# A change to a kernel

A Trainium2 kernel in Tile for eight cores. Each change is traced through the code before it is run; then its result is given, and at the end why.

## The inputs

From the reference program:

~~~python
D_MODEL = 1024
BATCH = 1
SEQ = 512
DEPTH = 1
NORM_EPS = 1e-6
RWKV_HEAD = 64
RWKV_HEADS = D_MODEL // RWKV_HEAD
RWKV_DIM = RWKV_HEADS * RWKV_HEAD
DECAY_LORA = 64
ICLR_LORA = 64
GATE_LORA = 160
GN_EPS = 64e-5
RWKV_SPLIT = (RWKV_DIM, RWKV_DIM, RWKV_DIM, DECAY_LORA, ICLR_LORA, GATE_LORA)
RWKV_COLS = sum(RWKV_SPLIT)
NSA_HEAD = 64
NSA_HEADS = D_MODEL // NSA_HEAD
NSA_GROUPS = 4
NSA_HPG = NSA_HEADS // NSA_GROUPS
NSA_KV = NSA_GROUPS * NSA_HEAD
CMP_BLOCK = 32
CMP_STRIDE = 16
CMP_HIDDEN = 128
SLC_BLOCK = 64
N_SELECT = 16
WINDOW = 512
Q_BLOCK = 128
NSA_SPLIT = (NSA_HEADS * NSA_HEAD,) + (NSA_KV,) * 6 + (3 * NSA_HEADS,)
NSA_COLS = sum(NSA_SPLIT)
GATE_COLS = 2 * D_MODEL
IN_COLS = RWKV_COLS + NSA_COLS + GATE_COLS
D_FF = ((8 * D_MODEL // 3 + 255) // 256) * 256
CONV_W = 3
NEG_INF = -1e30
TINY = 1e-30
FORCE = 1e9
kernel_name = "hybrid_rwkv7_nsa_convffn"
~~~

The reference program's inputs, by name, type and shape, before any split over the cores:

~~~text
x: bfloat16 [1, 512, 1024]
norm_mix_pre: bfloat16 [1, 1024]
norm_mix_post: bfloat16 [1, 1024]
norm_ffn_pre: bfloat16 [1, 1024]
norm_ffn_post: bfloat16 [1, 1024]
w_in: bfloat16 [1, 1024, 8016]
rwkv_mu: bfloat16 [1, 3360]
rwkv_w0: bfloat16 [1, 1024]
rwkv_w2: bfloat16 [1, 64, 1024]
rwkv_a0: bfloat16 [1, 1024]
rwkv_a2: bfloat16 [1, 64, 1024]
rwkv_g2: bfloat16 [1, 160, 1024]
rwkv_k_k: bfloat16 [1, 1024]
rwkv_k_a: bfloat16 [1, 1024]
rwkv_r_k: bfloat16 [1, 16, 64]
rwkv_ln_w: bfloat16 [1, 1024]
rwkv_ln_b: bfloat16 [1, 1024]
cmp_pos_k: bfloat16 [1, 32, 64]
cmp_w1_k: bfloat16 [1, 2048, 128]
cmp_w2_k: bfloat16 [1, 128, 64]
cmp_pos_v: bfloat16 [1, 32, 64]
cmp_w1_v: bfloat16 [1, 2048, 128]
cmp_w2_v: bfloat16 [1, 128, 64]
w_branch_rwkv: bfloat16 [1, 1024, 1024]
w_branch_nsa: bfloat16 [1, 1024, 1024]
w_out: bfloat16 [1, 1024, 1024]
ffn_up: bfloat16 [1, 1024, 5632]
ffn_conv_w: bfloat16 [1, 3, 5632]
ffn_conv_b: bfloat16 [1, 5632]
ffn_down: bfloat16 [1, 2816, 1024]
~~~

## The kernel

This version passes the check below. Parts that the changes do not touch are left out, as marked.

~~~python
import numpy as np
import ml_dtypes
import concourse.bass as bass
from concourse import mybir
BF = mybir.dt.bfloat16
F32 = mybir.dt.float32
AF = mybir.ActivationFunctionType
OP = mybir.AluOpType
AX = mybir.AxisListType
GROUPS = [list(range(8))]
P = 128
S = 512
D = 1024
DFF = 2816
RW = 3360
NSA0 = RW
GATE0 = RW + 2608
NCMP = 31
NEG = -1.0e30
DECAY_C = float(np.exp(-0.5) * 0.5)
FT = [(0, 128), (128, 128), (256, 96)]
def input_shard_spec():
# ... lines 23 to 49 left out
    two = lambda m: np.concatenate([m, m], 0)
# ... lines 51 to 91 left out
FIFO = {"sums", "nm", "pbc", "pb", "PT", "osc", "ux", "sl", "st", "p_at", "p_pt", "p_po", "p_z", "p_up"}
class _Tl:
    def __init__(s, shape, dt, make, cls, cap, psum):
        s.shape, s.dt, s.make, s.cls, s.cap, s.psum = list(shape), dt, make, cls, cap, psum
        s.slot, s.obj = 0, None
        s.users, s.acc, s.seq, s.lastpe = [], [], 0, None
    def real(s):
        if s.obj is None:
            s.obj = s.make(s.shape, s.dt, s.slot)
        return s.obj
    def __getitem__(s, idx):
        return _Ap(s, ()).__getitem__(idx)
class _Ap:
    def __init__(s, tl, chain, reg=None, free=0):
        s.tl, s.chain, s.reg, s.free = tl, chain, reg, free
    def __getitem__(s, idx):
        if s.reg is not None:
            return _Ap(s.tl, s.chain + (("__getitem__", (idx,), {}),), s.reg, s.free)
        ix = idx if isinstance(idx, tuple) else (idx,)
        reg, free = [], 1
        for d, n in enumerate(s.tl.shape):
            i = ix[d] if d < len(ix) else slice(None)
            if isinstance(i, slice):
                a, b = i.start or 0, n if i.stop is None else i.stop
            else:
                a, b = i, i + 1
            reg.append((a, b))
            if d:
                free *= b - a
        return _Ap(s.tl, (("__getitem__", (idx,), {}),), tuple(reg), free)
    def _m(s, name, *a, **k):
        return _Ap(s.tl, s.chain + ((name, a, k),), s.reg, s.free)
    def rearrange(s, *a, **k):
        return s._m("rearrange", *a, **k)
    def unsqueeze(s, *a, **k):
        return s._m("unsqueeze", *a, **k)
    def to_broadcast(s, *a, **k):
        return s._m("to_broadcast", *a, **k)
    def real(s):
        r = s.tl.real()
        for name, a, k in s.chain:
            r = getattr(r, name)(*a, **k)
        return r
class _Op:
    __slots__ = ("eng", "emits", "dur", "lat", "preds", "succs", "tls", "prio", "end", "n", "left", "kb", "idx", "name", "kb2", "nm")
class _Sched:
    def brk(s):
        s.cut = True
    def __init__(s):
        s.ops, s.last_sp, s.tags, s.bias, s.cnt, s.cut = [], None, {}, 0.0, {}, False
    def add(s, eng, emit, dur, lat, reads, writes, kb=0, name=""):
        o = s.ops[-1] if s.ops and eng == "PE" and s.ops[-1].eng == "PE" else None
        if o is not None and (s.cut or o.dur > PE_MAX or o.kb is not writes[0].tl):
            o = None
        s.cut = False
        merged = o is not None
        if merged:
            o.emits.append(emit)
            o.dur += dur
        else:
            o = _Op()
            o.eng, o.emits, o.dur, o.lat, o.kb, o.name = eng, [emit], dur, lat, kb, name
            import sys as _s; f=_s._getframe(1)
            while f.f_code.co_name in ("call","add","coll"): f=f.f_back
            o.kb2=f.f_lineno
            o.preds, o.tls, o.idx, o.prio = {}, [], len(s.ops), s.bias
            if eng == "PE":
                o.kb, o.dur = writes[0].tl, dur + PE_SW
        def dep(p, same_ok):
            if p is not o:
                o.preds[p] = max(o.preds.get(p, 0.0), 0.0 if p.eng == eng and (same_ok or eng == "SP") else p.lat)
        for wr, aps in ((False, reads), (True, writes)):
            for ap in aps:
                tl = ap.tl
                if tl not in o.tls:
                    o.tls.append(tl)
                    if not tl.users and tl.cls is None and tl.make.tag is not None:
                        old = s.tags.get(tl.make.tag)
                        if old is not None:
                            for p in old.users:
                                dep(p, False)
                        s.tags[tl.make.tag] = tl
                    if not tl.users and tl.cls in FIFO:
                        tl.seq = s.cnt[tl.cls] = s.cnt.get(tl.cls, 0) + 1
                    tl.users.append(o)
                if tl.psum and wr and eng == "PE":
                    if tl.lastpe is not None:
                        dep(tl.lastpe, True)
                    tl.lastpe = o
                for p, reg, pw in tl.acc:
                    if not (wr or pw):
                        continue
                    if tl.psum and (p.eng == "PE") != (eng == "PE"):
                        hit = True
                    else:
                        hit = all(a < d and c < b for (a, b), (c, d) in zip(reg, ap.reg))
                    if hit:
                        dep(p, eng == "PE")
                if wr:
                    tl.acc = [x for x in tl.acc if not all(c <= a and b <= d for (a, b), (c, d) in zip(x[1], ap.reg))]
                tl.acc.append((o, ap.reg, wr))
        if eng == "SP":
            if s.last_sp is not None:
                o.preds.setdefault(s.last_sp, 0.0)
            s.last_sp = o
        o.n = len(o.preds)
        if not merged:
            s.ops.append(o)
        return o
    def run(s, caps, t0, total):
        ops = s.ops
        for o in ops:
            o.succs, o.end = [], None
        for o in ops:
            for p, l in o.preds.items():
                p.succs.append((o, l))
        for o in reversed(ops):
            m = 0.0
            for q, l in o.succs:
                m = max(m, l + q.prio)
            o.prio += m + o.dur
        engs = {}
        free = {}
        chan = t0
        live, nxt = {}, {}
        slots = {}
        ready = {o: t0 for o in ops}
        for o in ops:
            o.left = o.n
            engs.setdefault(o.eng, [])
            free[o.eng] = t0
            if o.n == 0:
                engs[o.eng].append(o)
        users_left = {}
        for o in ops:
            for tl in o.tls:
                users_left[tl] = users_left.get(tl, 0) + 1
        tl_end = {}
        started = set()
        order = []
        left = len(ops)
        def pool(tl):
            return "PSUM" if tl.psum else tl.cls
        def slot_time(o):
            t = 0.0
            for tl in o.tls:
                if tl.cls is None or tl in started:
                    continue
                if live.get(tl.cls, 0) >= tl.cap or (tl.seq and tl.seq != nxt.get(tl.cls, 0) + 1):
                    return None
                ps = slots.setdefault(pool(tl), [0.0] * (total if tl.psum else tl.cap))
                fr = [x for x in ps if x is not None]
                if not fr:
                    return None
                t = max(t, min(fr))
            return t
        while left:
            best = None
            for e, cand in engs.items():
                fe = free[e]
                starts = []
                for o in cand:
                    st = slot_time(o)
                    if st is None:
                        continue
                    starts.append((max(fe, ready[o], st), o))
                if not starts:
                    continue
                mn = min(x[0] for x in starts)
                st, o = max((x for x in starts if x[0] <= mn + 0.08), key=lambda x: (x[1].prio, -x[1].idx))
                if best is None or st < best[0]:
                    best = (st, o, e)
            if best is None:
                raise RuntimeError("schedule stuck: " + " ".join(c.name for v in engs.values() for c in v[:3]))
            st, o, e = best
            for tl in o.tls:
                if tl.cls is None or tl in started:
                    continue
                ps = slots[pool(tl)]
                cnd = [(x, i) for i, x in enumerate(ps) if x is not None]
                old = [c for c in cnd if c[0] <= st]
                x, i = max(old) if old and not tl.psum else min(cnd)
                ps[i] = None
                tl.slot = i
                live[tl.cls] = live.get(tl.cls, 0) + 1
                nxt[tl.cls] = nxt.get(tl.cls, 0) + 1
                started.add(tl)
            end = st + o.dur
            free[e] = end + (0.0 if e == "PE" else 0.025)
            if o.eng == "SP" and o.kb:
                chan = max(chan, st + 1.2) + o.kb / 180.0
                o.lat = chan + 0.6 - end
            o.end = end
            engs[e].remove(o)
            order.append((st, o))
            left -= 1
            for tl in o.tls:
                users_left[tl] -= 1
                tl_end[tl] = max(tl_end.get(tl, 0.0), end + 0.12)
                if tl.cls is not None and users_left[tl] == 0:
                    slots[pool(tl)][tl.slot] = tl_end[tl]
                    live[tl.cls] -= 1
            for q, l in o.succs:
                ready[q] = max(ready[q], end + (o.lat if o.eng == "SP" and o.kb and q.eng != "SP" else l))
                q.left -= 1
                if q.left == 0:
                    engs[q.eng].append(q)
        return order
class _Mk:
    def __init__(s, pool, name, tag, fmt=None):
        s.pool, s.name, s.tag, s.fmt = pool, name, tag, fmt
    def __call__(s, shape, dt, slot):
        if s.fmt is not None:
            return s.pool.tile(shape, dt, name=f"{s.fmt}{slot}", tag=f"{s.fmt}{slot}")
        return s.pool.tile(shape, dt, name=s.name, tag=s.tag or s.name)
class _Eng:
    def __init__(s, sch, eng, real):
        s.sch, s.eng, s.real = sch, eng, real
    def cost(s, name, a, k, out):
        e = s.eng
        aps = [x for x in list(a) + list(k.values()) if isinstance(x, _Ap)]
        free = out.free if isinstance(out, _Ap) else 128
        small = any(x is not out and x.free == 1 for x in aps)
        if name in ("tensor_reduce", "bn_stats"):
            free = a[1].free
        if e == "PE":
            r = out.reg[0][1] - out.reg[0][0]
            f = 0.25 if r <= 32 else 0.5 if r <= 64 else 1.0
            return max(0.02, free * PE_NS * f)
        bf = all(x.tl.dt == BF and not x.tl.psum for x in aps if x.free > 1)
        if e == "DVE":
            rate = 0.96
            if name == "tensor_tensor_scan":
                rate = 0.48
            elif bf and name == "tensor_tensor":
                rate = 1.92
            elif bf and name in ("tensor_scalar", "tensor_copy"):
                rate = 3.84
            return 0.068 + (0.06 if small else 0.0) + free / rate / 1e3
        if e == "ACT":
            return 0.05 + free / 1200.0 + (0.093 if small else 0.0)
        if e == "POOL":
            if k.get("op") == OP.pow or OP.pow in a:
                return 0.35 + 0.16 * free
            if name == "memset":
                return 0.03 + free * 0.0008
            if name == "tensor_scalar" and not small:
                return 0.1 + free * 0.00095
            return 0.1 + free * (0.0028 if small and out.tl.dt == F32 else 0.002)
        return 0.4
    def __getattr__(s, name):
        def call(*a, **k):
            kb = k.pop("kb", 0)
            out = a[0] if a else k.get("out")
            writes = [x for x in (out, k.get("accum_out")) if isinstance(x, _Ap)]
            reads = [x for x in list(a[1:]) + [v for q, v in k.items() if q not in ("out", "accum_out")] if isinstance(x, _Ap)]
            dur = s.cost(name, a, k, out)
            lat = 0.12
            if name == "dma_start":
                if s.eng == "POOL":
                    dur, lat = 0.45, 4.2 if not sch_late[0] else 8.0
                else:
                    dur, lat = 0.4, 2.3
            def emit():
                f = lambda x: x.real() if isinstance(x, _Ap) else x() if callable(x) else x
                return getattr(s.real, name)(*[f(x) for x in a], **{q: f(v) for q, v in k.items()})
            return s.sch.add(s.eng, emit, dur, lat, reads, writes, kb, name)
        return call
PE_NS = 0.0006
PE_MAX = 0.6
PE_SW = 0.05
sch_late = [0]
T_START = 8.6
BIAS = {'vv': 6.0, 'zg': -16.5, 'y0': 14.0, 'akr': 18.0, 'cmp': 25, 'misc': -30, 'q': -3.0, 'vt2': 38, 'kt': 19.5, 'vt0': -4.0, 'vt1': 40, 'am': -10.5, 'rr': -30, 'vt3': -1.5, 'z': 16.0, 'w': 15.0, 'lv': 21.5, 'mixer1': -2.5, 'final1': -10.5, 'up1': 5.0, 'kr': -29.5, 'lo1': 6.5, 'at0': 5.0, 'at2': 3.5, 'up0': -1.0, 'at1': 1.5, 'y1': 11.0, 'down0': -7.5, 'down1': -17.0, 'final0': -26, 'mixer0': -0.5}
def kernel(tc, ins, outs):
    nc = tc.nc
    sch = _Sched()
    sch_late[0] = 0
    V, A, G, T, SY = (_Eng(sch, e, r) for e, r in (("DVE", nc.vector), ("ACT", nc.scalar), ("POOL", nc.gpsimd), ("PE", nc.tensor), ("SP", nc.sync)))
    out = outs[0]
    big, off, kaug_np, caug_np, qaug_np = _tables()
    d_const = nc.inline_tensor(big, name="d_const")
    d_kaug = nc.inline_tensor(kaug_np, name="d_kaug")
    d_caug = nc.inline_tensor(caug_np, name="d_caug")
    d_qaug = nc.inline_tensor(qaug_np, name="d_qaug")
    NB = big.shape[1]
    ET = mybir.EngineType
    def bc(ap, shape):
        return ap.to_broadcast(shape)
    with (
        tc.sbuf_pool(name="w", bufs=1) as wp_,
        tc.psum_pool(name="pp", bufs=1) as pp_,
        tc.manual_schedule(engines={ET.PE, ET.Pool, ET.DVE, ET.Activation, ET.SP}),
    ):
        def W(shape, dt, name, tag=None):
            return _Tl(shape, dt, _Mk(wp_, name, tag), None, 0, False)
        def R(cls, cap, shape, dt):
            return _Tl(shape, dt, _Mk(wp_, None, None, "r_" + cls), cls, cap, False)
        def PS(cls, shape, dt=F32):
            return _Tl(shape, dt, _Mk(pp_, None, None, "ps"), "p_" + cls, CAPS[cls], True)
        CAPS = dict(ht=6, pj=3, sm=2, lv=3, at=3, pt=2, po=2, z=2, tl=4, up=3)
        def mixt():
            return R("uu", 3, [P, S], F32)
        x_sb = W([P, 4, D], BF, "x_sb", "t0")
        x0 = ins["x"]
        cst = W([P, NB], BF, "cst")
        gm8 = W([8, P], BF, "gm8")
        for i in range(2):
            SY.dma_start(out=x_sb[:, i, :], in_=x0[0, i * 128:(i + 1) * 128, :], kb=150)
        SY.dma_start(out=cst[:, 0:P], in_=d_const[:, 0:P], kb=32)
        for i in range(2, 4):
            SY.dma_start(out=x_sb[:, i, :], in_=x0[0, i * 128:(i + 1) * 128, :], kb=150)
        SY.dma_start(out=gm8[:], in_=ins["norm_mix_pre"][0, :].rearrange("(k p) -> k p", p=P), kb=2)
        def C(name):
            o, n = off[name]
            return cst[:, o:o + n]
        ident = C("ident")
        nhalf = W([P, 16], F32, "nhalf")
        vrow = W([16, P], BF, "vrow")
        G.memset(vrow[:], 0.0)
        G.memset(nhalf[:], -0.5)
        regs = {}
        def pid():
            if "s" not in regs:
                regs["s"] = nc.sync.partition_id()
            return regs["s"]
        def grp():
            if "r" not in regs:
                regs["r"] = nc.sync.snap(pid() // 2)
            return regs["r"]
        vidx = {}
        mu = ins["rwkv_mu"]
        for r, nm in enumerate(("mu_l0", "mu_l1", "mu_l2", "mu_r", "mu_k", "mu_v", "w0", "a0", "k_k", "k_a", "r_k", "ln_w", "ln_b")):
            vidx[nm] = r
        G.dma_start(out=vrow[0:2, :], in_=mu[0, 3072:3328].rearrange("(k p) -> k p", p=P))
        for nm in ("w0", "a0", "k_k", "k_a"):
            G.dma_start(out=vrow[vidx[nm]:vidx[nm] + 1, :], in_=ins["rwkv_" + nm][0:1, :])
        G.dma_start(out=vrow[2:3, 0:32], in_=mu[0:1, 3328:3360])
        ss = W([P, 4], F32, "ss")
        rstd = W([P, 4], F32, "rstd")
        hT = W([P, 8, S], BF, "hT", "t1")
        dgs = []
        for i in range(4):
            junk = R("junk", 2, [P, D], BF)
            if i % 2 == 0:
                A.activation(junk[:], x_sb[:, i, :], AF.Square, accum_out=ss[:, i:i + 1])
            else:
                V.scalar_tensor_tensor(junk[:], x_sb[:, i, :], 1.0, x_sb[:, i, :], OP.mult, OP.mult, accum_out=ss[:, i:i + 1])
            V.tensor_scalar(ss[:, i:i + 1], ss[:, i:i + 1], 1.0 / D, 1e-6, OP.mult, OP.add)
            G.tensor_tensor(rstd[:, i:i + 1], ss[:, i:i + 1], nhalf[:, 0:1], OP.pow)
            dg = W([P, P], BF, f"dg{i}")
            V.tensor_scalar(dg[:], ident, rstd[:, i:i + 1], None, OP.mult)
            dgs.append(dg)
        gm = W([P, 8], F32, "gm")
        pg8 = PS("sm", [P, 8], BF)
        T.transpose(pg8[:], gm8[:], cst[0:8, 0:8])
        V.tensor_copy(gm[:], pg8[:])
        for k in range(8):
            pt = PS("ht", [P, 4, P])
            for i in range(4):
                sch.brk()
                T.matmul(pt[:, i, :], x_sb[:, i, k * 128:(k + 1) * 128], dgs[i][:], start=True, stop=True)
            if k % 2:
                V.tensor_scalar(hT[:, k, :], pt[:].rearrange("p a b -> p (a b)"), gm[:, k:k + 1], None, OP.mult)
            else:
                A.activation(hT[:, k, :], pt[:].rearrange("p a b -> p (a b)"), AF.Copy, scale=gm[:, k:k + 1])
        sch_late[0] = 1
        G.dma_start(out=vrow[10:11, :], in_=ins["rwkv_r_k"][:, :, :].rearrange("o h n -> o (h n)"))
        for nm in ("ln_w", "ln_b"):
            G.dma_start(out=vrow[vidx[nm]:vidx[nm] + 1, :], in_=ins["rwkv_" + nm][0:1, :])
        w_in = ins["w_in"][0, :, :].rearrange("(k p) c -> p k c", p=P)
        wl = W([P, 8, 288], BF, "wl", "g_wl")
        wrkv = W([P, 6192], BF, "wrkv", "t4")
        wr = lambda j, k: wrkv[:, (8 * j + k) * 128:(8 * j + k) * 128 + 128]
        wkv3 = wrkv[:, 3072:6192].rearrange("p (k c) -> p k c", k=8)
        wkv = lambda k, a, b: wrkv[:, 3072 + 390 * k + a:3072 + 390 * k + b]
        wzq = W([P, 3, 8, P], BF, "wzq", "t0")
        SY.dma_start(out=vrow[3:6, :], in_=lambda: mu[0, 0:3072].rearrange("(j c) -> j c", c=1024)[:, bass.ds(pid() * 128, 128)], kb=2)
        SY.dma_start(out=wl[:], in_=w_in[:, :, 3072:3360], kb=460)
        for j in (1, 0, 2):
            SY.dma_start(out=wrkv[:, 1024 * j:1024 * j + 1024].rearrange("p (k c) -> p k c", k=8), in_=lambda j=j: w_in[:, :, bass.ds(pid() * 128 + j * 1024, 128)], kb=256)
        w2 = W([P, P], BF, "w2")
        g2 = W([P, 2, P], BF, "g2")
        SY.dma_start(out=w2[0:64, :], in_=ins["rwkv_w2"][0, :, :], kb=16)
        SY.dma_start(out=w2[64:128, :], in_=ins["rwkv_a2"][0, :, :], kb=16)
        SY.dma_start(out=cst[:, P:NB], in_=d_const[:, P:NB], kb=300)
        SY.dma_start(out=wzq[:, 2, :, :], in_=lambda: w_in[:, :, bass.ds(pid() * 128 + NSA0, 128)], kb=256)
        for sl_, j in enumerate((0, 1, 2, 4, 3, 5)):
            SY.dma_start(out=wkv3[:, :, 64 * sl_:64 * sl_ + 64], in_=lambda j=j: w_in[:, :, bass.ds(grp() * 64 + (NSA0 + 1024 + 256 * j), 64)], kb=128)
        SY.dma_start(out=wkv3[:, :, 384:390], in_=lambda: w_in[:, :, bass.ds(pid() * 6 + (NSA0 + 2560), 6)], kb=60)
        w1 = W([P, 32, P], BF, "w1", "t2")
        wc2 = W([P, 2, 64], BF, "wc2")
        posr = W([32, P], BF, "posr")
        qT = W([P, 2, S], BF, "qT")
        kT = W([P, 2, S], BF, "kT")
        kcT = W([P, 32], BF, "kcT")
        for h in range(2):
            SY.dma_start(out=qT[64:68, h, :], in_=lambda h=h: d_qaug[bass.ds(pid(), 1), h, :, :].rearrange("o r s -> (o r) s"), kb=4)
            SY.dma_start(out=kT[64:68, h, :], in_=d_kaug[:, :], kb=4)
        SY.dma_start(out=kcT[64:68, :], in_=d_caug[:, :], kb=1)
        for h, nm in enumerate("kv"):
            SY.dma_start(out=w1[64 * h:64 * h + 64, :, :], in_=ins["cmp_w1_" + nm][0, :, :].rearrange("(l d) c -> d l c", d=64), kb=512)
            SY.dma_start(out=wc2[:, h, :], in_=ins["cmp_w2_" + nm][0, :, :], kb=16)
            SY.dma_start(out=posr[:, 64 * h:64 * h + 64], in_=ins["cmp_pos_" + nm][0, :, :], kb=4)
        SY.dma_start(out=g2[:, 0, :], in_=ins["rwkv_g2"][0, 0:128, :], kb=32)
        SY.dma_start(out=g2[0:32, 1, :], in_=ins["rwkv_g2"][0, 128:160, :], kb=8)
        for j in range(2):
            SY.dma_start(out=wzq[:, j, :, :], in_=lambda j=j: w_in[:, :, bass.ds(pid() * 128 + (GATE0 + 1024 * j), 128)], kb=256)
        wA = W([P, 8, D], BF, "wA", "wA")
        wB = W([P, 8, D], BF, "wB")
        wO = W([P, 8, D], BF, "wO")
        SY.dma_start(out=wA[:], in_=ins["w_branch_rwkv"][0, :, :].rearrange("(k p) c -> p k c", p=P), kb=1200)
        SY.dma_start(out=wB[:], in_=ins["w_branch_nsa"][0, :, :].rearrange("(k p) c -> p k c", p=P), kb=1200)
        xs = W([P, 2, 256], BF, "xs")
        for g in range(4):
            SY.dma_start(out=xs[32 * g:32 * g + 32, :, :], in_=lambda g=g: x0[0, :, :].rearrange("(u q) d -> q u d", u=2)[bass.ds(pid() * 32, 32), :, 256 * g:256 * g + 256], kb=16)
        gr4 = W([4, 3, 256], BF, "gr4")
        for n, nm in enumerate(("norm_mix_post", "norm_ffn_pre", "norm_ffn_post")):
            SY.dma_start(out=gr4[:, n, :], in_=ins[nm][0, :].rearrange("(g c) -> g c", g=4), kb=2)
        SY.dma_start(out=wO[:], in_=ins["w_out"][0, :, :].rearrange("(k p) c -> p k c", p=P), kb=1400)
        vrow2 = W([24, P], BF, "vrow2")
        G.memset(vrow2[:], 0.0)
        for j in range(2):
            for ti, (fo, fn) in enumerate(FT):
                r = (j * 3 + ti) * 4
                SY.dma_start(out=vrow2[r:r + 3, 0:fn], in_=lambda j=j, fo=fo, fn=fn: ins["ffn_conv_w"][0, :, bass.ds(pid() * 352 + (DFF * j + fo), fn)], kb=1)
                SY.dma_start(out=vrow2[r + 3:r + 4, 0:fn], in_=lambda j=j, fo=fo, fn=fn: ins["ffn_conv_b"][0:1, bass.ds(pid() * 352 + (DFF * j + fo), fn)], kb=1)
        sch.bias = BIAS.get("w", 0.0)
        vc = W([P, 16], F32, "vc")
        ps = PS("sm", [P, 16], BF)
        T.transpose(ps[:, 0:10], vrow[0:10, :], cst[0:10, 0:10])
        V.tensor_copy(vc[:, 0:10], ps[:, 0:10])
        ps = PS("sm", [P, 16], BF)
        T.transpose(ps[:, 0:16], vrow[0:16, :], cst[0:16, 0:16])
        V.tensor_copy(vc[:, 10:13], ps[:, 10:13])
        def vcol(name, n=P, p0=0):
            r = vidx[name]
            return vc[p0:p0 + n, r:r + 1]
        mu0 = vidx["mu_l0"]
        omm = W([P, 6], F32, "omm")
        V.tensor_scalar(omm[:], vc[:, mu0:mu0 + 6], -1.0, 1.0, OP.mult, OP.add)
        hb = W([P, 8], F32, "hb")
        w0i = vidx["w0"]
        V.tensor_scalar(hb[:, 0:2], vc[:, w0i:w0i + 2], 0.5, None, OP.mult)
        V.tensor_scalar(hb[:, 2:4], vc[:, w0i + 2:w0i + 4], -1.0, None, OP.mult)
        V.tensor_scalar(hb[:, 4:5], hb[:, 3:4], 1.0, None, OP.add)
        oab = W([P, 2, 8, 2, 32], BF, "oab")
        def proj(lhs, n=P):
            pp = PS("pj", [P, S])
            for k in range(8):
                T.matmul(pp[0:n, :], lhs(k), hT[:, k, :], start=(k == 0), stop=(k == 7))
            return pp
        def mix(pp, mi, name, n=P):
            t = mixt()
            A.activation(t[0:n, :], pp[0:n, :], AF.Copy, scale=omm[0:n, mi:mi + 1])
            o = W([P, S], BF, name)
            V.scalar_tensor_tensor(o[0:n, 1:S], pp[0:n, 0:S - 1], vc[0:n, mu0 + mi:mu0 + mi + 1], t[0:n, 1:S], OP.mult, OP.add)
            G.tensor_copy(o[0:n, 0:1], t[0:n, 0:1])
            return o
# ... lines 551 to 558 left out
        PC = W([P, 8, 1], F32, "PC")
# ... lines 560 to 570 left out
        sch.bias = BIAS.get("kr", 0.0)
# ... lines 572 to 593 left out
        AR = W([P, 8, 2, 64], BF, "AR")
        BK = W([P, 2, 8, 64], BF, "BK")
# ... lines 596 to 601 left out
        kb = W([P, S], BF, "kb", "g_kkr")
        V.tensor_tensor(kb[:], kk[:], an[:], OP.mult)
        V.tensor_tensor(BK[:, 0, :, :], r3(kb), Ei[:], OP.mult)
        sch.bias = BIAS.get("rr", 0.0)
        rr = mix(proj(lambda k: wr(0, k)), 3, "rr")
        V.tensor_tensor(AR[:, :, 1, :], r3(rr), E1[:], OP.mult)
        sch.bias = BIAS.get("vv", 0.0)
# ... lines 609 to 613 left out
        HS = [slice(0, 64), slice(64, 128)]
# ... lines 615 to 617 left out
        ABR = W([P, 8, 2, 64], BF, "ABR")
        AKR = W([P, 8, 2, 64], BF, "AKR")
        RHS = W([P, 8, 2, 64], BF, "RHS")
        Am = W([P, 5, 8, 64], BF, "Am", "g_Am")
        WU = W([P, 8, 2, 64], BF, "WU")
        MT = W([P, 8, 64], BF, "MT")
# ... lines 624 to 629 left out
        def each(hf):
            for c in range(4 * hf, 4 * hf + 4):
                for h in HS:
                    yield c - 4 * hf, c, h
        sch.bias = BIAS.get("am", 0.0)
# ... lines 635 to 656 left out
        sch.bias = BIAS.get("lv", 0.0)
        TKV = W([P, 2, 3, 4, 64], BF, "TKV")
# ... lines 659 to 661 left out
        for l in range(5):
            sch.bias = BIAS.get("lv", 0.0)
            for hf in range(2):
# ... lines 665 to 667 left out
                X = tnt(f"X{hf}")
# ... lines 669 to 682 left out
            if l == 0:
                sch.bias = BIAS.get("akr", 0.0)
                for hf in range(2):
# ... lines 686 to 693 left out
                    V.tensor_tensor(AKR[:, q4, :, :].rearrange("p c a b -> p c (a b)"), pt[:], mts, OP.mult)
                    pt = PS("pj", [P, 3, 4, 64], BF)
                    for c4, c, h in each(hf):
                        T.transpose(pt[h, 0, c4, :], vv[h, c * 64:(c + 1) * 64], i64(h))
                        T.transpose(pt[h, 1, c4, :], BK[h, 0, c, :], i64(h))
                        T.transpose(pt[h, 2, c4, :], BK[h, 1, c, :], i64(h))
                    A.copy(TKV[:, hf, :, :, :], pt[:])
                    pxx = PS("pj", [P, 4, 64])
                    for c4, c, h in each(hf):
                        T.matmul(pxx[h, c4, :], AKR[h, c, 0, :], Vt(h, c), start=True, stop=True)
                    A.copy(RHS[:, q4, 1, :], pxx[:])
        for hf in range(2):
            q4 = H4[hf]
            pt = PS("lv", [P, 4, P])
            for c4, c, h in each(hf):
                T.matmul(pt[h, c4, :], TT[hf][h, c4, :], RHS[h, c, :, :].rearrange("p a b -> p (a b)"), start=True, stop=True)
            (V.tensor_copy if hf == 0 else A.copy)(WU[:, q4, :, :].rearrange("p c a b -> p c (a b)"), pt[:])
            pt = PS("lv", [P, 2, 4, 64])
            for c4, c, h in each(hf):
# ... lines 713 to 717 left out
        sch.bias = BIAS.get("z", 0.0)
        Z = W([P, 8, 64], BF, "Z")
        for c in range(7):
            pz = PS("z", [P, 64])
            for h in HS:
                T.matmul(pz[h, :], Kt(h, c), Vt(h, c), start=True, stop=False)
                T.matmul(pz[h, :], Bt(h, c), WU[h, c, 1, :], start=False, stop=(c == 0))
            sch.brk()
            if c > 0:
                for h in HS:
                    T.matmul(pz[h, :], MT[h, c, :], Z[h, c, :], start=False, stop=True)
            V.tensor_scalar(Z[:, c + 1, :], pz[:], PC[:, c, :], None, OP.mult)
        sch.bias = BIAS.get("lo1", 0.0)
        sg = W([P, 2, S], BF, "sg")
        lo1 = mix(proj(lambda k: wl[:, k, 128:256]), 1, "lo1")
        A.activation(sg[:, 0, :], lo1[:], AF.Tanh, scale=0.5)
        lo2 = mix(proj(lambda k: wl[:, k, 256:288], 32), 2, "lo2", 32)
        A.activation(sg[0:32, 1, :], lo2[0:32, :], AF.Tanh, scale=0.5)
        G.tensor_scalar(sg[:, 0, :], sg[:, 0, :], 0.5, 0.5, OP.mult, OP.add)
        G.tensor_scalar(sg[0:32, 1, :], sg[0:32, 1, :], 0.5, 0.5, OP.mult, OP.add)
        rk = W([P, S], BF, "rk")
        V.tensor_scalar(rk[:], rr[:], vcol("r_k"), None, OP.mult)
        G.tensor_tensor(rk[:], rk[:], k1[:], OP.mult)
        pg = PS("pj", [P, S])
        T.matmul(pg[:], g2[:, 0, :], sg[:, 0, :], start=True, stop=False)
        T.matmul(pg[:], g2[0:32, 1, :], sg[0:32, 1, :], start=False, stop=True)
        gg = W([P, S], BF, "gg", "g_th")
        A.copy(gg[:], pg[:])
        pb = PS("pj", [P, S])
        T.matmul(pb[:], C("ones_blk"), rk[:], start=True, stop=True)
        bon = W([P, S], F32, "bon")
        V.tensor_tensor(bon[:], pb[:], vv[:], OP.mult)
        A.activation(bon[:], bon[:], AF.Identity, bias=vcol("ln_b"))
        yn = W([P, 8, 64], BF, "yn", "g_invb")
        oo = W([P, S], BF, "oo", "g_k2")
        for hf in range(2):
            sch.bias = BIAS.get(f"y{hf}", 0.0)
            py = PS("lv", [P, 4, 64])
            for c4 in range(4):
                c = 4 * hf + c4
                for h in HS:
                    T.matmul(py[h, c4, :], AKR[h, c, 1, :], Vt(h, c), start=True, stop=False)
                    T.matmul(py[h, c4, :], ABR[h, c, 1, :], WU[h, c, 1, :], start=False, stop=(c == 0))
                if c > 0:
                    for h in HS:
                        T.matmul(py[h, c4, :], R2[h, c, :], Z[h, c, :], start=False, stop=True)
            mv = W([P, 4, 2], F32, f"mv{hf}")
            for c4 in range(4):
                st = R("st", 4, [P, 6], F32)
                V.bn_stats(st[:], py[:, c4, :])
                V.bn_aggr(mv[:, c4, :], st[:])
            rs = W([P, 2, 4, 1], F32, f"rs{hf}")
            V.tensor_scalar(rs[:, 0, :, :], mv[:, :, 1:2], 64e-5, None, OP.add)
            G.tensor_tensor(rs[:, 1, :, :], rs[:, 0, :, :], nhalf[:, 0:4].unsqueeze(2), OP.pow)
            for c4 in range(4):
                V.tensor_scalar(yn[:, 4 * hf + c4, :], py[:, c4, :], mv[:, c4, 0:1], rs[:, 1, c4, :], OP.subtract, OP.mult)
# ... lines 774 to 779 left out
        sch.bias = BIAS.get("q", 0.0)
        pp = proj(lambda k: wzq[:, 2, k, :])
        A.activation(qT[0:64, 0, :], pp[0:64, :], AF.Copy, scale=0.125)
        A.activation(qT[0:64, 1, :], pp[64:128, :], AF.Copy, scale=0.125)
        sch.bias = BIAS.get("kt", 0.0)
        pp = proj(lambda k: wkv(k, 128, 256))
        A.copy(kT[0:64, 0, :], pp[0:64, :])
        A.copy(kT[0:64, 1, :], pp[64:128, :])
        sch.bias = BIAS.get("cmp", 0.0)
        kcv = W([P, S], BF, "kcv")
        pp = proj(lambda k: wkv(k, 0, 128))
# ... lines 791 to 801 left out
        sch.bias = BIAS.get("cmp", 0.0)
# ... lines 803 to 808 left out
        pp = PS("sm", [P, 32], BF)
# ... lines 810 to 831 left out
        def coll(src, dst, a2a_, dur):
            def emit():
                d, s_ = dst.real(), src.real()
                with tc.collective(replica_groups=GROUPS, shared_outs=[d], sems=1) as cc:
                    (recv,) = cc.sems
                    if a2a_:
                        inc = cc.remote_dma_broadcast_einops(d, s_, remote_sem=recv, rearrange="R P S F -> S P R F")
                    else:
                        inc = cc.remote_dma_broadcast_einops(d, s_, remote_sem=recv, repeat="R P F -> S P R F")
                    cc.wait_inc(recv, inc, acquire=[d])
            sch.add("POOL", emit, dur, 2.0, [src], [dst], 0, "coll")
        sch.bias = BIAS.get("zg", 0.0)
# ... lines 844 to 859 left out
        for i in range(4):
# ... lines 861 to 878 left out
            PT = R("PT", 4, [P, S], BF)
# ... lines 880 to 884 left out
            for gi in range(0, 4, per):
# ... lines 886 to 899 left out
                PT = R("PT", 4, [P, S], BF)
# ... lines 901 to 914 left out
        sch.bias = BIAS.get("misc", 0.0)
# ... lines 916 to 934 left out
        SY.dma_start(out=wD[:, 0:2, :], in_=ins["ffn_down"][0, 0:256, :].rearrange("(k p) c -> p k c", p=P), kb=300)
        SY.dma_start(out=wD[0:96, 2, :], in_=ins["ffn_down"][0, 256:352, :], kb=110)
        oall = W([P, 2, 8, 2, 32], BF, "oall", "g_u1")
        QG = [slice(32 * g, 32 * g + 32) for g in range(4)]
# ... lines 939 to 944 left out
        fall = W([P, 2, 8, 256], BF, "fall", "wA")
# ... lines 946 to 948 left out
        def rstat(u, n, sap):
            j2 = R("j2", 2, [P, 256], BF)
            A.activation(j2[:], sap, AF.Square, accum_out=s3[:, u, n, 0:1])
            pq = PS("sm", [P, 1])
            T.matmul(pq[:], pairf[:], s3[:, u, n, 0:1], start=True, stop=True)
            V.tensor_scalar(s3[:, u, n, 1:2], pq[:], 1.0 / D, 1e-6, OP.mult, OP.add)
            G.tensor_tensor(s3[:, u, n, 2:3], s3[:, u, n, 1:2], nhalf[:, 0:1], OP.pow)
            return s3[:, u, n, 2:3]
        def tr2(src, cls):
            ph = PS("tl", [P, 2, P], BF)
            for b in range(2):
                T.transpose(ph[:, b, :], src[:, 128 * b:128 * b + 128], ident)
            o = R(cls, 2, [P, 2, P], BF)
            V.tensor_copy(o[:], ph[:])
            return o
        def mixer(u):
            sch.bias = BIAS.get(f"mixer{u}", 0.0)
            ob = oab[:, u, :, :, :].rearrange("p s a t -> p s (a t)")
            coll(ob, oall[:, u, :, :, :].rearrange("p s a t -> p s (a t)"), True, 1.7)
            ms = []
            for a, w in enumerate((wA, wB)):
                pb_ = PS("tl", [P, 256])
                for k in range(8):
                    for g in range(4):
                        T.matmul(pb_[QG[g], :], oall[:, u, k, a, :], w[:, k, 256 * g:256 * g + 256], start=(k == 0), stop=(k == 7))
                m_ = tmp()
                V.tensor_tensor(m_[:], pb_[:], zs[:, u, a, :], OP.mult)
                ms.append(m_)
            m = R("m", 2, [P, 256], BF)
            V.tensor_tensor(m[:], ms[0][:], ms[1][:], OP.add)
            mT = tr2(m, "mT")
            py = PS("tl", [P, 256])
            for b in range(2):
                for kg in range(4):
                    for g in range(4):
                        T.matmul(py[QG[g], :], mT[:, b, 32 * kg:32 * kg + 32], wO[:, 2 * kg + b, 256 * g:256 * g + 256],
                                 start=(b == 0 and kg == 0), stop=(b == 1 and kg == 3))
            r1 = rstat(u, 0, py[:])
            yg = tmp()
            V.tensor_tensor(yg[:], py[:], grow[:, 0, :], OP.mult)
            V.scalar_tensor_tensor(x1[:, u, :], yg[:], r1, xs[:, u, :], OP.mult, OP.add)
            r2 = rstat(u, 1, x1[:, u, :])
            xg = tmp()
            V.tensor_tensor(xg[:], x1[:, u, :], grow[:, 1, :], OP.mult)
            h2b = R("h2b", 2, [P, 256], BF)
            V.tensor_scalar(h2b[:], xg[:], r2, None, OP.mult)
            h2T = tr2(h2b, "h2T")
            coll(h2T[:].rearrange("p b q -> p (b q)"), hA[:, u, :, :], False, 2.8)
        def up(u):
            sch.bias = BIAS.get(f"up{u}", 0.0)
            hu = hA[:, u, :, :].rearrange("p r (b g t) -> p b g r t", b=2, g=4)
            for ti, (fo, fn) in enumerate(FT):
                us = []
                for j in range(2):
                    pp = PS("up", [P, 256])
                    for b in range(2):
                        for g in range(4):
                            T.matmul(pp[0:fn, :].rearrange("p (r t) -> p r t", t=32), wU[:, j, 2 * g + b, fo:fo + fn], hu[:, b, g, :, :],
                                     start=(b == 0 and g == 0), stop=(b == 1 and g == 3))
                    b0 = (j * 3 + ti) * 4
                    uu = R("ux", 4, [P, 258], F32)
                    n1, n2 = (256, 256) if u == 0 else (255, 254)
                    if u == 0:
                        G.memset(uu[:, 256:258], 0.0)
                    A.activation(uu[0:fn, 0:256], pp[0:fn, :], AF.Identity, bias=v2[0:fn, b0 + 3:b0 + 4], scale=v2[0:fn, b0 + 2:b0 + 3])
                    if u == 1:
                        G.tensor_tensor(uu[0:fn, 0:2], uu[0:fn, 0:2], hal[0:fn, ti, j, :], OP.add)
                    V.scalar_tensor_tensor(uu[0:fn, 1:1 + n1], pp[0:fn, 0:n1], v2[0:fn, b0 + 1:b0 + 2], uu[0:fn, 1:1 + n1], OP.mult, OP.add)
                    V.scalar_tensor_tensor(uu[0:fn, 2:2 + n2], pp[0:fn, 0:n2], v2[0:fn, b0:b0 + 1], uu[0:fn, 2:2 + n2], OP.mult, OP.add)
                    if u == 0:
                        G.tensor_copy(hal[0:fn, ti, j, :], uu[0:fn, 256:258])
                    us.append(uu)
                sl = R("sl", 2, [P, 256], BF)
                A.activation(sl[0:fn, :], us[0][0:fn, 0:256], AF.Silu)
                V.tensor_tensor(actt[0:fn, u, ti, :], sl[0:fn, :], us[1][0:fn, 0:256], OP.mult)
        def down(u):
            sch.bias = BIAS.get(f"down{u}", 0.0)
            for kq in range(4):
                pd = PS("tl", [P, 2, 256])
                for k2_ in range(2):
                    kd = 2 * kq + k2_
                    for ti, (fo, fn) in enumerate(FT):
                        T.matmul(pd[:, k2_, :], wD[0:fn, ti, 128 * kd:128 * kd + 128], actt[0:fn, u, ti, :], start=(ti == 0), stop=(ti == 2))
                (A.copy if kq % 2 == 0 else V.tensor_copy)(part[:, u, :, 2 * kq:2 * kq + 2, :].rearrange("p r k t -> p k r t"), pd[:].rearrange("p k (r t) -> p k r t", t=32))
            coll(part[:, u, :, :, :].rearrange("p r k t -> p r (k t)"), pall[:, u, :, :, :].rearrange("p r k t -> p r (k t)"), True, 2.8)
        def final(u):
            sch.bias = BIAS.get(f"final{u}", 0.0)
            pf = PS("tl", [P, 256])
            for b in range(2):
                for r_ in range(8):
                    for g in range(4):
                        T.matmul(pf[QG[g], 128 * b:128 * b + 128], pall[:, u, r_, 2 * g + b, :], ident, start=(r_ == 0), stop=(r_ == 7))
            r3_ = rstat(u, 2, pf[:])
            t3 = tmp()
            V.tensor_tensor(t3[:], pf[:], grow[:, 2, :], OP.mult)
            V.scalar_tensor_tensor(fin[:, u, :], t3[:], r3_, x1[:, u, :], OP.mult, OP.add)
            coll(fin[:, u, :], fall[:, u, :, :], False, 2.8)
            for g in range(4):
                SY.dma_start(out=out[0, 256 * u:256 * u + 256, 256 * g:256 * g + 256].rearrange("(r t) c -> t r c", t=32), in_=fall[QG[g], u, :, :])
        for u in range(2):
            mixer(u)
        for u in range(2):
            up(u)
            down(u)
        for u in range(2):
            final(u)
        global DUMP
        DUMP = []
        for st, o in sch.run(CAPS, T_START, 8):
            r = [f() for f in o.emits]
            DUMP.append((st, o.eng, o.name, o.kb2 - 3, o.dur, o.prio, r))
~~~

## The check

Each version is built for the chip and then run in the instruction-level simulator with its race detector on. The run must end, and the outputs must be finite and agree with the reference within bounds. A version can fail by a data race, a semaphore race, a deadlock, NaN or inf, wrong values, a read of memory that it has not written, or a refusal by the build. The simulator fills memory that was never written with NaN and refuses most reads of bytes that still belong to an earlier tile. Tile gives a tile its slot at its first write; tiles of one tag take their slots in the order in which the code first writes them, while other ready work may be reordered; a deadlock over slots is found when the kernel is built. The race detector takes semaphore waits and drains, with what follows from them, as order. Queue order serves between TensorE's matmuls and transposes, except in the row-tile case below; on another engine it does not order a compute instruction's write after an earlier compute instruction's read, whatever the distance. It also counts as data races, when nothing orders them, two engines on one PSUM bank and 32-partition quadrant, reads included; two matmuls from different row tiles of one tiling mode into one bank and quadrant; and two Pool instructions in which different Q7 cores both read or both write the same 16 partitions, the cores being counted from each operand's start partition. A wait on an engine's compute instruction covers its earlier compute instructions. Most reads of SBUF or PSUM bytes last written under another tensor's name are refused, padding included.

## Change 1, to the kernel above

~~~diff
--- before.py
+++ after.py
@@ -138,7 +138,7 @@
     def brk(s):
         s.cut = True
     def __init__(s):
-        s.ops, s.last_sp, s.tags, s.bias, s.cnt, s.cut = [], None, {}, 0.0, {}, False
+        s.ops, s.last_sp, s.tags, s.bias, s.cnt, s.cut, s.after = [], None, {}, 0.0, {}, False, None
     def add(s, eng, emit, dur, lat, reads, writes, kb=0, name=""):
         o = s.ops[-1] if s.ops and eng == "PE" and s.ops[-1].eng == "PE" else None
         if o is not None and (s.cut or o.dur > PE_MAX or o.kb is not writes[0].tl):
@@ -190,6 +190,8 @@
                 if wr:
                     tl.acc = [x for x in tl.acc if not all(c <= a and b <= d for (a, b), (c, d) in zip(x[1], ap.reg))]
                 tl.acc.append((o, ap.reg, wr))
+        if s.after is not None and not merged:
+            dep(s.after, False)
         if eng == "SP":
             if s.last_sp is not None:
                 o.preds.setdefault(s.last_sp, 0.0)
@@ -213,6 +215,7 @@
         engs = {}
         free = {}
         chan = t0
+        comp = []
         live, nxt = {}, {}
         slots = {}
         ready = {o: t0 for o in ops}
@@ -254,6 +257,8 @@
                     st = slot_time(o)
                     if st is None:
                         continue
+                    if e == "SP" and len(comp) >= 8:
+                        st = max(st, comp[-8])
                     starts.append((max(fe, ready[o], st), o))
                 if not starts:
                     continue
@@ -281,6 +286,7 @@
             if o.eng == "SP" and o.kb:
                 chan = max(chan, st + 1.2) + o.kb / 180.0
                 o.lat = chan + 0.6 - end
+                comp.append(chan + 0.5)
             o.end = end
             engs[e].remove(o)
             order.append((st, o))
@@ -327,7 +333,7 @@
                 rate = 1.92
             elif bf and name in ("tensor_scalar", "tensor_copy"):
                 rate = 3.84
-            return 0.068 + (0.06 if small else 0.0) + free / rate / 1e3
+            return 0.068 + (0.06 if small and free > 16 else 0.0) + free / rate / 1e3
         if e == "ACT":
             return 0.05 + free / 1200.0 + (0.093 if small else 0.0)
         if e == "POOL":
@@ -362,6 +368,7 @@
 PE_SW = 0.05
 sch_late = [0]
 T_START = 8.6
+NWARM = 15
 BIAS = {'vv': 6.0, 'zg': -16.5, 'y0': 14.0, 'akr': 18.0, 'cmp': 25, 'misc': -30, 'q': -3.0, 'vt2': 38, 'kt': 19.5, 'vt0': -4.0, 'vt1': 40, 'am': -10.5, 'rr': -30, 'vt3': -1.5, 'z': 16.0, 'w': 15.0, 'lv': 21.5, 'mixer1': -2.5, 'final1': -10.5, 'up1': 5.0, 'kr': -29.5, 'lo1': 6.5, 'at0': 5.0, 'at2': 3.5, 'up0': -1.0, 'at1': 1.5, 'y1': 11.0, 'down0': -7.5, 'down1': -17.0, 'final0': -26, 'mixer0': -0.5}
 def kernel(tc, ins, outs):
     nc = tc.nc
@@ -407,6 +414,12 @@
             return cst[:, o:o + n]
         ident = C("ident")
         nhalf = W([P, 16], F32, "nhalf")
+        warm = W([P, S], BF, "warm", "g_u1")
+        V.memset(warm[:], 0.0625)
+        pw_ = PS("sm", [P, S])
+        for _ in range(NWARM):
+            sch.brk()
+            T.matmul(pw_[:], warm[:, 0:P], warm[:], start=True, stop=True)
         vrow = W([16, P], BF, "vrow")
         G.memset(vrow[:], 0.0)
         G.memset(nhalf[:], -0.5)
@@ -426,18 +439,22 @@
         G.dma_start(out=vrow[0:2, :], in_=mu[0, 3072:3328].rearrange("(k p) -> k p", p=P))
         for nm in ("w0", "a0", "k_k", "k_a"):
             G.dma_start(out=vrow[vidx[nm]:vidx[nm] + 1, :], in_=ins["rwkv_" + nm][0:1, :])
-        G.dma_start(out=vrow[2:3, 0:32], in_=mu[0:1, 3328:3360])
-        ss = W([P, 4], F32, "ss")
+        G.dma_start(out=vrow[2:3, :].rearrange("o (g c) -> o g c", g=4), in_=mu[0:1, 3328:3360].unsqueeze(1).to_broadcast([1, 4, 32]))
+        ss = W([P, 6], F32, "ss")
         rstd = W([P, 4], F32, "rstd")
         hT = W([P, 8, S], BF, "hT", "t1")
         dgs = []
         for i in range(4):
             junk = R("junk", 2, [P, D], BF)
-            if i % 2 == 0:
-                A.activation(junk[:], x_sb[:, i, :], AF.Square, accum_out=ss[:, i:i + 1])
+            ca, cv = ((0, D), None) if i % 2 == 0 else (None, (0, D)) if i == 1 else ((0, 512), (512, D))
+            if ca:
+                A.activation(junk[:, ca[0]:ca[1]], x_sb[:, i, ca[0]:ca[1]], AF.Square, scale=1.0 / 32, accum_out=ss[:, i:i + 1])
+            if cv:
+                V.scalar_tensor_tensor(junk[:, cv[0]:cv[1]], x_sb[:, i, cv[0]:cv[1]], 1.0 / D, x_sb[:, i, cv[0]:cv[1]], OP.mult, OP.mult, accum_out=ss[:, 5:6] if ca else ss[:, i:i + 1])
+            if ca and cv:
+                V.tensor_scalar(ss[:, i:i + 1], ss[:, i:i + 1], ss[:, 5:6], 1e-6, OP.add, OP.add)
             else:
-                V.scalar_tensor_tensor(junk[:], x_sb[:, i, :], 1.0, x_sb[:, i, :], OP.mult, OP.mult, accum_out=ss[:, i:i + 1])
-            V.tensor_scalar(ss[:, i:i + 1], ss[:, i:i + 1], 1.0 / D, 1e-6, OP.mult, OP.add)
+                G.tensor_scalar(ss[:, i:i + 1], ss[:, i:i + 1], 1e-6, None, OP.add)
             G.tensor_tensor(rstd[:, i:i + 1], ss[:, i:i + 1], nhalf[:, 0:1], OP.pow)
             dg = W([P, P], BF, f"dg{i}")
             V.tensor_scalar(dg[:], ident, rstd[:, i:i + 1], None, OP.mult)
@@ -456,9 +473,11 @@
             else:
                 A.activation(hT[:, k, :], pt[:].rearrange("p a b -> p (a b)"), AF.Copy, scale=gm[:, k:k + 1])
         sch_late[0] = 1
+        sch.after = sch.ops[-1]
         G.dma_start(out=vrow[10:11, :], in_=ins["rwkv_r_k"][:, :, :].rearrange("o h n -> o (h n)"))
         for nm in ("ln_w", "ln_b"):
             G.dma_start(out=vrow[vidx[nm]:vidx[nm] + 1, :], in_=ins["rwkv_" + nm][0:1, :])
+        sch.after = None
         w_in = ins["w_in"][0, :, :].rearrange("(k p) c -> p k c", p=P)
         wl = W([P, 8, 288], BF, "wl", "g_wl")
         wrkv = W([P, 6192], BF, "wrkv", "t4")
@@ -475,10 +494,10 @@
         SY.dma_start(out=w2[0:64, :], in_=ins["rwkv_w2"][0, :, :], kb=16)
         SY.dma_start(out=w2[64:128, :], in_=ins["rwkv_a2"][0, :, :], kb=16)
         SY.dma_start(out=cst[:, P:NB], in_=d_const[:, P:NB], kb=300)
-        SY.dma_start(out=wzq[:, 2, :, :], in_=lambda: w_in[:, :, bass.ds(pid() * 128 + NSA0, 128)], kb=256)
         for sl_, j in enumerate((0, 1, 2, 4, 3, 5)):
             SY.dma_start(out=wkv3[:, :, 64 * sl_:64 * sl_ + 64], in_=lambda j=j: w_in[:, :, bass.ds(grp() * 64 + (NSA0 + 1024 + 256 * j), 64)], kb=128)
         SY.dma_start(out=wkv3[:, :, 384:390], in_=lambda: w_in[:, :, bass.ds(pid() * 6 + (NSA0 + 2560), 6)], kb=60)
+        SY.dma_start(out=wzq[:, 2, :, :], in_=lambda: w_in[:, :, bass.ds(pid() * 128 + NSA0, 128)], kb=256)
         w1 = W([P, 32, P], BF, "w1", "t2")
         wc2 = W([P, 2, 64], BF, "wc2")
         posr = W([32, P], BF, "posr")
@@ -494,7 +513,8 @@
             SY.dma_start(out=wc2[:, h, :], in_=ins["cmp_w2_" + nm][0, :, :], kb=16)
             SY.dma_start(out=posr[:, 64 * h:64 * h + 64], in_=ins["cmp_pos_" + nm][0, :, :], kb=4)
         SY.dma_start(out=g2[:, 0, :], in_=ins["rwkv_g2"][0, 0:128, :], kb=32)
-        SY.dma_start(out=g2[0:32, 1, :], in_=ins["rwkv_g2"][0, 128:160, :], kb=8)
+        for g in range(4):
+            SY.dma_start(out=g2[32 * g:32 * g + 32, 1, :], in_=ins["rwkv_g2"][0, 128:160, :], kb=8)
         for j in range(2):
             SY.dma_start(out=wzq[:, j, :, :], in_=lambda j=j: w_in[:, :, bass.ds(pid() * 128 + (GATE0 + 1024 * j), 128)], kb=256)
         wA = W([P, 8, D], BF, "wA", "wA")
@@ -731,16 +751,26 @@
         sg = W([P, 2, S], BF, "sg")
         lo1 = mix(proj(lambda k: wl[:, k, 128:256]), 1, "lo1")
         A.activation(sg[:, 0, :], lo1[:], AF.Tanh, scale=0.5)
-        lo2 = mix(proj(lambda k: wl[:, k, 256:288], 32), 2, "lo2", 32)
-        A.activation(sg[0:32, 1, :], lo2[0:32, :], AF.Tanh, scale=0.5)
+        pp = PS("pj", [P, 129])
+        V.memset(pp[:, 0:1], 0.0)
+        for k in range(8):
+            for g in range(4):
+                z0 = 1 if g == 0 else 0
+                T.matmul(pp[32 * g:32 * g + 32, z0:129], wl[:, k, 256:288], hT[:, k, 128 * g - 1 + z0:128 * g + 128], start=(k == 0), stop=(k == 7))
+        lo2 = W([P, P], BF, "lo2")
+        t2_ = W([P, P], F32, "t2_")
+        A.activation(t2_[:], pp[:, 1:129], AF.Copy, scale=omm[:, 2:3])
+        V.scalar_tensor_tensor(lo2[:], pp[:, 0:128], vc[:, mu0 + 2:mu0 + 3], t2_[:], OP.mult, OP.add)
+        A.activation(sg[:, 1, 0:P], lo2[:], AF.Tanh, scale=0.5)
         G.tensor_scalar(sg[:, 0, :], sg[:, 0, :], 0.5, 0.5, OP.mult, OP.add)
-        G.tensor_scalar(sg[0:32, 1, :], sg[0:32, 1, :], 0.5, 0.5, OP.mult, OP.add)
+        G.tensor_scalar(sg[:, 1, 0:P], sg[:, 1, 0:P], 0.5, 0.5, OP.mult, OP.add)
         rk = W([P, S], BF, "rk")
         V.tensor_scalar(rk[:], rr[:], vcol("r_k"), None, OP.mult)
         G.tensor_tensor(rk[:], rk[:], k1[:], OP.mult)
         pg = PS("pj", [P, S])
         T.matmul(pg[:], g2[:, 0, :], sg[:, 0, :], start=True, stop=False)
-        T.matmul(pg[:], g2[0:32, 1, :], sg[0:32, 1, :], start=False, stop=True)
+        for g in range(4):
+            T.matmul(pg[:, 128 * g:128 * g + 128], g2[32 * g:32 * g + 32, 1, :], sg[32 * g:32 * g + 32, 1, 0:P], start=False, stop=True)
         gg = W([P, S], BF, "gg", "g_th")
         A.copy(gg[:], pg[:])
         pb = PS("pj", [P, S])
@@ -1044,7 +1074,7 @@
             V.scalar_tensor_tensor(fin[:, u, :], t3[:], r3_, x1[:, u, :], OP.mult, OP.add)
             coll(fin[:, u, :], fall[:, u, :, :], False, 2.8)
             for g in range(4):
-                SY.dma_start(out=out[0, 256 * u:256 * u + 256, 256 * g:256 * g + 256].rearrange("(r t) c -> t r c", t=32), in_=fall[QG[g], u, :, :])
+                (SY if g % 2 == 0 else A).dma_start(out=out[0, 256 * u:256 * u + 256, 256 * g:256 * g + 256].rearrange("(r t) c -> t r c", t=32), in_=fall[QG[g], u, :, :])
         for u in range(2):
             mixer(u)
         for u in range(2):
~~~

### Trace

1. The hunks in order, without judgement.
- `_Sched.__init__`, `add`: new field `after`; while set, each new op takes a dependency on it.
- `run`: list `comp`, which delays modelled SP starts after eight timed DMAs.
- `cost`: DVE small-operand surcharge only for `free > 16`.
- `NWARM`, `warm`: a [128,512] BF tile under tag `g_u1`, one `sm` PSUM tile, 15 matmuls.
- `vrow` row 2: 32 values repeated four times; `ss` widened to 6 columns; sums of squares split between ACT and DVE.
- `sch.after` set around three Pool DMAs into `vrow[10:13]`.
- The `wzq[:, 2]` load is issued after the `wkv3` loads.
- `g2[:, 1, :]`: four copies of the 32 rows.
- `lo2`: a [128,129] PSUM tile in four column groups; `pg` gets four accumulating matmuls.
- Output DMAs alternate between SP and ACT.

2. Scheduler hunks. `sch.after = sch.ops[-1]` follows the hT loop, whose k=7 trip ends in a `V.tensor_scalar`, so the anchor is an earlier DVE op. The three Pool DMAs depend only backwards, and `sch.after = None` ends it. `comp[-8]` only raises a start time and never returns None, so it cannot cause "schedule stuck". The surcharge changes only the modelled time. No cycle arises here.

3. Warm-up. `V.memset(warm[:], 0.0625)` writes all 512 columns before `T.matmul(pw_[:], warm[:, 0:P], warm[:], ...)` reads them. The output is 512 fp32 = 2048 bytes, one bank. All 15 matmuls use K=128 and M=128, one row tile, so queue order serves for the repeated writes. Is anything left live? `pw_` has no reader; its users end with trip 15, and `users_left` then returns the slot. `sm` has cap 2 and is not in `FIFO`. On tag `g_u1` a later tile such as `oall` takes dependencies from `old.users`. `oall` holds 2·8·2·32·2 = 2048 bytes against 1024 for `warm`, so the tag does not grow.

4. Row 2 of `vrow`. The destination is 4×32 = 128 distinct elements, and only the source repeats. After the transpose, column 2 of `vc` holds value p mod 32 on each partition p, and `omm` follows from it. The memset precedes the DMA on overlapping bytes, which `acc` and Tile both track.

5. Norm statistics.
- i=0: ACT with scale 1/32 sums x²/1024, then Pool adds 1e-6.
- i=1: DVE computes (x·1/1024)·x over 1024 columns, then Pool adds 1e-6.
- i=2: the same as i=0, ACT into `ss[:, 2:3]`, then Pool adds 1e-6.
- i=3: ACT takes columns 0:512 into `ss[:, 3:4]`, DVE takes 512:1024 into `ss[:, 5:6]`, and `V.tensor_scalar(..., ss[:, 5:6], 1e-6, OP.add, OP.add)` adds the two and the epsilon.

Could the i=3 read of column 5 come before its accumulate? The accumulate is registered in `acc` with region (5,6), the read hits it, and Tile's access history tracks the same pair, so Tile supplies the wait. A [P,1] scalar beside an immediate is legal on DVE. The Pool operands start at partition 0 throughout, so the same core holds the same partitions. The values match the old formula.

6. Loads. `wzq[:, 2]` moves within the SP list, yet still precedes `proj(lambda k: wzq[:, 2, k, :])`. The `g2` trips write partitions 0:32, 32:64, 64:96 and 96:128 of column 1, so every byte later read is written.

7. `lo2` projection. The tile is 129·4 = 516 bytes, within a bank. `V.memset(pp[:, 0:1], 0.0)` precedes the matmuls, and the overlap makes PE wait on DVE.
- g=0: z0=1, output columns 1:129, hT 0:128, 128 columns each.
- g=1: output 0:129, hT 127:256, 129 each.
- g=3: hT 383:512, 129 each.

Does one group's `start` at k=0 clear another's bits? Group g writes only quadrant g, and the Trainium skill's PSUM page makes the cleared region the bank times the quadrants written. The groups sit in four quadrants, so the partial sums survive the interleaving. All use K=128, one row tile and four column tiles, which that page allows in one bank on disjoint partitions. For g=0 column 0 stays 0.0, the value before the first token. `lo2` then takes current·omm + previous·mu, as `mix` did. `pp[:, 0:128]` is the only PSUM input of its instruction.

8. `sg[:, 1, 0:P]`. ACT writes 128 columns on all partitions, and Pool rescales them in place. The layout puts token 128g+t at partitions 32g.., column t. The four matmuls read `sg[32g:32g+32, 1, 0:P]` and write columns 128g:128g+128 of `pg`, so the indices agree.

9. The `pg` matmuls as TensorE sees them. `pg` is [128,512] fp32, exactly one bank. First comes `T.matmul(pg[:], g2[:, 0, :], sg[:, 0, :], start=True, stop=False)`, with K=128. Then come four with K=32 and M=128:
- g=0: operands start at partition 0, row tile 0, output partitions 0:128, columns 0:128.
- g=1: start 32, row tile 32, same partitions, columns 128:256.
- g=2: start 64, row tile 64, columns 256:384.
- g=3: start 96, row tile 96, columns 384:512.

All four share one tiling mode (32 rows by 128 columns), and each writes all four quadrants of the same bank.

10. Is there an order between them? The Trainium skill's tensor-engine page takes the row tile from where the operands start in SBUF and describes such matmuls as concurrent. Its PSUM page says different row tiles may not access one PSUM bank at the same time, and that software must synchronize them. Disjoint columns give no escape, because the conflict is by bank and quadrant. In `add`, the four are appended to one merged op, since `o.kb is writes[0].tl`; they are emitted back to back on `nc.tensor` with no wait. Tile gives these four TensorE instructions only queue order among themselves, which the check does not accept across row tiles of one tiling mode that write one bank and quadrant.

11. Did the old code do this? It had one K=32 matmul, `g2[0:32, 1, :]`, after a K=128 one: two modes and a single small row tile. The printed `h in HS` matmuls, such as `pz[h, :]`, use row tiles 0 and 64 but write partitions 0:64 and 64:128, separate quadrants. The change therefore introduces a new pairing.

12. Output DMAs. With g=1 and g=3 on `A`, `nc.scalar.dma_start` is a legal HWDGE issue. The targets are disjoint 256-column ranges, and `fall` is read only after the collective's acquire. `cost` handles the `ACT` case and `call` then overwrites the duration with 0.4. Nothing breaks there.

13. Weighing. The numbers through `lo2` and `pg` are right if the matmuls take effect one after another, and no space or slot fault appears. One fault is certain on every schedule: four row tiles write one bank and the same quadrants of `pg` with nothing but queue order between them. The forecast is a data race reported at the g=0 and g=1 matmuls into `pg`.

Verdict before the run: it fails with a data race (chance of passing: 6 in 100).

### Result

The version failed with a data race.

~~~text
concourse.bass_interp.WorkerRaceCondition: Worker process crashed during simulation: 1 (exit code 1), 2 (exit code 1), 3 (exit code 1), 4 (exit code 1), 5 (exit code 1), 6 (exit code 1), 7 (exit code 1), 8 (exit code 1)
Worker 1 raised bass_rust.PsumBankConflict: PSUM bank conflict (core 0): PE WRITE(ps7_1263) and the earlier PE WRITE(ps7_1263) both use PSUM bank 7, partitions 0-31, and nothing orders them: the earlier instruction is PE instruction #1404 and engine PE is only synchronized with PE instructions through #1384. PSUM collision: two Tensor Engine matmuls from different row tiles (stationary operands at SBUF partitions 0 and 32, tiling mode 32x128) write the same PSUM bank quadrant (partitions 0-127 and 0-127) without ordering. The PE array runs different row tiles of one tiling mode concurrently; o [cut]
Prior Instruction I-1265 :  PE Matmult out=[dt.float32@ps7_1263_set:[[512, 128], [1, 128]]] in=[dt.bfloat16@sg_531_set+512:[[1024, 32], [1, 128]], dt.bfloat16@g2_387_set+128:[[256, 32], [1, 128]]] start_tensor_calc=False stop_tensor_calc=True tile_size=(32, 128) tile_position=(0, 0) ldweights=False  layer=timed_kernel
Current Instruction I-1266 :  PE Matmult out=[dt.float32@ps7_1263_set+128:[[512, 128], [1, 128]]] in=[dt.bfloat16@sg_531_set+33280:[[1024, 32], [1, 128]], dt.bfloat16@g2_387_set+8320:[[256, 32], [1, 128]]] start_tensor_calc=False stop_tensor_calc=True tile_size=(32, 128) tile_position=(32, 0) ldweights=False  layer=timed_kernel
Prior Instruction Traceback:
File "kernel.py", line 1088, in kernel
r = [f() for f in o.emits]
File "kernel.py", line 363, in emit
return getattr(s.real, name)(*[f(x) for x in a], **{q: f(v) for q, v in k.items()})
~~~

## Why change 1 failed

Another version passed the same check. Against the failing version:

~~~diff
--- before.py
+++ after.py
@@ -513,8 +513,7 @@
             SY.dma_start(out=wc2[:, h, :], in_=ins["cmp_w2_" + nm][0, :, :], kb=16)
             SY.dma_start(out=posr[:, 64 * h:64 * h + 64], in_=ins["cmp_pos_" + nm][0, :, :], kb=4)
         SY.dma_start(out=g2[:, 0, :], in_=ins["rwkv_g2"][0, 0:128, :], kb=32)
-        for g in range(4):
-            SY.dma_start(out=g2[32 * g:32 * g + 32, 1, :], in_=ins["rwkv_g2"][0, 128:160, :], kb=8)
+        SY.dma_start(out=g2[0:32, 1, :], in_=ins["rwkv_g2"][0, 128:160, :], kb=8)
         for j in range(2):
             SY.dma_start(out=wzq[:, j, :, :], in_=lambda j=j: w_in[:, :, bass.ds(pid() * 128 + (GATE0 + 1024 * j), 128)], kb=256)
         wA = W([P, 8, D], BF, "wA", "wA")
@@ -761,16 +760,16 @@
         t2_ = W([P, P], F32, "t2_")
         A.activation(t2_[:], pp[:, 1:129], AF.Copy, scale=omm[:, 2:3])
         V.scalar_tensor_tensor(lo2[:], pp[:, 0:128], vc[:, mu0 + 2:mu0 + 3], t2_[:], OP.mult, OP.add)
-        A.activation(sg[:, 1, 0:P], lo2[:], AF.Tanh, scale=0.5)
+        for g in range(4):
+            A.activation(sg[0:32, 1, 128 * g:128 * g + 128], lo2[32 * g:32 * g + 32, :], AF.Tanh, scale=0.5)
         G.tensor_scalar(sg[:, 0, :], sg[:, 0, :], 0.5, 0.5, OP.mult, OP.add)
-        G.tensor_scalar(sg[:, 1, 0:P], sg[:, 1, 0:P], 0.5, 0.5, OP.mult, OP.add)
+        G.tensor_scalar(sg[0:32, 1, :], sg[0:32, 1, :], 0.5, 0.5, OP.mult, OP.add)
         rk = W([P, S], BF, "rk")
         V.tensor_scalar(rk[:], rr[:], vcol("r_k"), None, OP.mult)
         G.tensor_tensor(rk[:], rk[:], k1[:], OP.mult)
         pg = PS("pj", [P, S])
         T.matmul(pg[:], g2[:, 0, :], sg[:, 0, :], start=True, stop=False)
-        for g in range(4):
-            T.matmul(pg[:, 128 * g:128 * g + 128], g2[32 * g:32 * g + 32, 1, :], sg[32 * g:32 * g + 32, 1, 0:P], start=False, stop=True)
+        T.matmul(pg[:], g2[0:32, 1, :], sg[0:32, 1, :], start=False, stop=True)
         gg = W([P, S], BF, "gg", "g_th")
         A.copy(gg[:], pg[:])
         pb = PS("pj", [P, S])
~~~

The fault is the loop `for g in range(4): T.matmul(pg[:, 128 * g:128 * g + 128], g2[32 * g:32 * g + 32, 1, :], sg[32 * g:32 * g + 32, 1, 0:P], ...)`. The operands start at SBUF partitions 0, 32, 64 and 96, so the four matmuls sit on four row tiles of mode 32x128. Each writes partitions 0-127 of `pg`, which is one bank ([128,512] fp32, 2048 bytes). They are merged into one PE op and emitted back to back, with only queue order between them. The message names the pair I-1265 (tile_position (0, 0)) and I-1266 (tile_position (32, 0)), both in bank 7, with PE synchronized only through #1384 while the earlier instruction is #1404. Disjoint columns do not help, because the conflict goes by bank and quadrant.

The rule is in the message and in the Trainium skill's PSUM page.

The repair's single `T.matmul(pg[:], g2[0:32, 1, :], sg[0:32, 1, :], ...)` uses one small row tile. The `sg[0:32, 1, 128 * g:128 * g + 128]` activations and the single `g2[0:32, 1, :]` load feed it. This cures the fault, since no second row tile of that mode writes `pg`.

A chip would be harmed too: the same page reports error 1004 at 4 or more fp32 columns per matmul, and these have 128. This kernel was not run on one.

The trace in hindsight. Steps 9 and 10 decided it: four row tiles, one bank, the same quadrants, nothing but queue order. The message prints that same pair and mode. Recounted: `pg` 512·4 = 2048 bytes; the `lo2` PSUM tile 129·4 = 516; `oall` 2·8·2·32·2 = 2048 bytes per partition against 1024 for `warm`. Step 11 rested on printed lines only; others are left out. The passing version keeps the scheduler hunks, the warm-up, the `vrow` broadcast, the split sums, the column-tiled `lo2` projection and the ACT output DMAs, so the closings of steps 2 to 5, 7 and 12 hold in the simulator. The fourfold `g2` load and the packed `sg` layout are gone from it, so the `g2` half of step 6 and step 8 stay untested there; the moved `wzq[:, 2]` load of step 6 is kept.

To carry over. When a small-K matmul is split so that its operands start at partitions 0, 32, 64 and 96, check that each row tile's output has its own PSUM bank or quadrant, or that a wait or an explicit drain orders the row tiles; disjoint columns of one bank are not enough.
